# A change to a kernel

A Trainium2 kernel in raw Bass. Each change is traced through the code before it is run; then its result is given, and at the end why.

## The inputs

From the reference program:

~~~python
D_MODEL = 1024
BATCH = 1
SEQ = 256
DEPTH = 2
N_MIXERS = 2
N_CONV = (DEPTH + 1) // 2
N_NSA = DEPTH // 2
CONV_WIDTH = 31
HEAD_DIM = 64
N_HEADS = D_MODEL // HEAD_DIM
N_KV = 4
GROUP = N_HEADS // N_KV
CMP_BLOCK = 32
CMP_STRIDE = 16
CMP_HIDDEN = 256
SLC_BLOCK = 64
N_SEL = 16
WINDOW = 512
Q_BLOCK = 32
ROPE_THETA = 10000.0
NSA_IN = N_HEADS * HEAD_DIM + 6 * N_KV * HEAD_DIM + 3 * N_HEADS
N_GROUPS = 4
EXPERTS_PER_GROUP = 8
N_EXPERTS = N_GROUPS * EXPERTS_PER_GROUP
EXPERT_TOPK = 2
D_EXPERT = 512
EXPERT_BLOCK = 256
PLE_DIM = 256
EPS = 1e-6
NEG = -1e30
kernel_name = "hybrid_conv_nsa_hmoe_ple"
_drawn_inputs = setup_inputs
def setup_inputs(seed: int = 0) -> dict:
    key = jax.random.key(seed)
    ks = iter(jax.random.split(key, 40))
    D, F = D_MODEL, D_EXPERT
    def nrm(shape, fan_in):
        return jax.random.normal(next(ks), shape, jnp.float32) * (fan_in ** -0.5)
    def gain(shape):
        return 1.0 + 0.02 * jax.random.normal(next(ks), shape, jnp.float32)
    def small(shape, s=0.02):
        return s * jax.random.normal(next(ks), shape, jnp.float32)
    x = jax.random.normal(next(ks), (BATCH, SEQ, D), jnp.float32)
    p = jax.random.normal(next(ks), (DEPTH, BATCH, SEQ, PLE_DIM), jnp.float32)
    offset = jax.random.randint(next(ks), (BATCH, 1), 0, 1024, dtype=jnp.int32)
    positions = (offset + jnp.arange(SEQ, dtype=jnp.int32)[None, :]).astype(jnp.int32)
    return {
        "x": x, "p": p, "positions": positions,
        "g_mix": gain((DEPTH, D)), "g_ffn": gain((DEPTH, D)), "g_ple": gain((DEPTH, D)),
        "conv_w_pw1": nrm((N_CONV, D, 2 * D), D), "conv_b_pw1": small((N_CONV, 2 * D)),
        "conv_w_dw": nrm((N_CONV, CONV_WIDTH, D), CONV_WIDTH), "conv_b_dw": small((N_CONV, D)),
        "conv_ln_g": gain((N_CONV, D)), "conv_ln_b": small((N_CONV, D)),
        "conv_w_pw2": nrm((N_CONV, D, D), D), "conv_b_pw2": small((N_CONV, D)),
        "nsa_w_in": nrm((N_NSA, D, NSA_IN), D),
        "nsa_q_norm": gain((N_NSA, HEAD_DIM)), "nsa_k_norm": gain((N_NSA, 3, HEAD_DIM)),
        "nsa_cmp_pe": small((N_NSA, 2, CMP_BLOCK, HEAD_DIM), 0.1),
        "nsa_cmp_w1": nrm((N_NSA, 2, CMP_BLOCK * HEAD_DIM, CMP_HIDDEN), CMP_BLOCK * HEAD_DIM),
        "nsa_cmp_w2": nrm((N_NSA, 2, CMP_HIDDEN, HEAD_DIM), CMP_HIDDEN),
        "nsa_w_out": nrm((N_NSA, N_HEADS * HEAD_DIM, D), N_HEADS * HEAD_DIM),
        "moe_w_rg": nrm((DEPTH, D, N_GROUPS), D), "moe_b_rg": small((DEPTH, N_GROUPS), 0.01),
        "moe_w_re": nrm((DEPTH, D, N_EXPERTS), D), "moe_b_re": small((DEPTH, N_EXPERTS), 0.01),
        "moe_w_gate": nrm((DEPTH, N_EXPERTS, D, F), D), "moe_w_up": nrm((DEPTH, N_EXPERTS, D, F), D),
        "moe_w_down": nrm((DEPTH, N_EXPERTS, F, D), F),
        "ple_w_proj": nrm((DEPTH, PLE_DIM, D), PLE_DIM), "ple_w_gate": nrm((DEPTH, D, D), D),
    }
def setup_inputs(seed=0):
    import zlib
    import numpy as np
    out = dict(_drawn_inputs(seed))
    spreads = {}
    factors = {'g_ple': 8.0, 'nsa_q_norm': 8.0, 'nsa_k_norm': 8.0, 'moe_b_rg': 2.769, 'moe_b_re': 4.107}
    for name, (base, spread) in spreads.items():
        noise = np.random.default_rng([zlib.crc32(name.encode()), seed]).standard_normal(out[name].shape)
        drawn = base * np.exp(spread * noise) if base else spread * noise
        out[name] = __import__('jax').numpy.asarray(drawn.astype(out[name].dtype))
    for name, factor in factors.items():
        out[name] = (out[name] * factor).astype(out[name].dtype)
    return out
~~~

## The kernel

This version passes the check below. Parts that the changes do not touch are left out, as marked.

~~~python
from contextlib import ExitStack
import numpy as np
import concourse.bass as bass
from concourse import mybir
ALU = mybir.AluOpType
ACT = mybir.ActivationFunctionType
F32 = mybir.dt.float32
I32 = mybir.dt.int32
U32 = mybir.dt.uint32
AX = mybir.AxisListType
P = 128
DEPTH = 2
D = 1024
T = 256
NT = T // P
KD = D // P
# ... lines 17 to 20 left out
NG, NE, NEG_E = 4, 32, 8
# ... lines 22 to 26 left out
NEG = -1e30
# ... lines 28 to 49 left out
def build(nc, x, p, positions, g_mix, g_ffn, g_ple, conv_w_pw1, conv_b_pw1, conv_w_dw, conv_b_dw,
# ... lines 51 to 53 left out
    with ExitStack() as ctx:
# ... lines 55 to 58 left out
        PS = ctx.enter_context(nc.psum_tensor("PS", [P, 8, 512], F32))
# ... lines 60 to 62 left out
        hn = sb("hn", [P, NT, D])
# ... lines 64 to 66 left out
        ones = sb("ones", [P, P])
        upper = sb("upper", [P, P])
# ... lines 69 to 71 left out
        wr = sb("wr", [P, DEPTH, KD, NG + NE])
        rowb = sb("rowb", [P, DEPTH * (NG + NE)])
# ... lines 74 to 77 left out
        iote = sb("iote", [P, 32])
# ... lines 79 to 98 left out
        sel = [carve(64).rearrange("p (t s) -> p t s", t=2) for _ in range(2)]
# ... lines 100 to 114 left out
        S4 = carve(4).rearrange("p (t a) -> p t a", t=2)
# ... lines 116 to 121 left out
        dg = rt(8).rearrange("p (t e) -> p t e", t=2)
        eg = rt(8).rearrange("p (t e) -> p t e", t=2)
        cg = rt(8).rearrange("p (t e) -> p t e", t=2)
        og = rt(8).rearrange("p (t e) -> p t e", t=2)
        lm = rt(64).rearrange("p (t e) -> p t e", t=2)
        top = rt(16).rearrange("p (t n) -> p t n", t=2)
        at2 = rt(4).rearrange("p (k t) -> p k t", k=2)
        dd2 = rt(128).rearrange("p (k t e) -> p k t e", k=2, t=2)
        O12 = rt(128).rearrange("p (k t e) -> p k t e", k=2, t=2)
        Cc = rt(64).rearrange("p (t e) -> p t e", t=2)
        excmp = rt(8)[:, 0:7]
        sm = rt(32).rearrange("p (n t) -> p n t", t=2)
# ... lines 134 to 195 left out
        cT = hn[:, :, :].rearrange("p t (k q) -> p (t k) q", q=T)
        S = ring[:, 1, :]
# ... lines 198 to 209 left out
        qT = hn[:, :, :].rearrange("p t (k q) -> p (t k) q", q=T)
# ... lines 211 to 226 left out
        c_pool, c_dve, c_act = sem("c_pool"), sem("c_dve"), sem("c_act")
# ... lines 228 to 236 left out
        rt_mm, rt_d, rt_e, rt_c, rt_pf, rt_s, rt_row, row_dve, row_act, tab_ok = [
            sem(s) for s in ("rt_mm", "rt_d", "rt_e", "rt_c", "rt_pf", "rt_s", "rt_row", "row_dve",
                             "row_act", "tab_ok")]
        sel_ok, wT_ok, wT_free = sem("sel_ok"), sem("wT_ok"), sem("wT_free")
# ... lines 241 to 264 left out
        def _(sp):
# ... lines 266 to 271 left out
            def expert(L, e, s, used=None, held=None):
                if used is not None:
# ... lines 274 to 277 left out
                if used is not None:
# ... lines 279 to 281 left out
            def experts(L):
# ... lines 283 to 303 left out
                if L == 0:
                    sp.wait_ge(pp_mm, 4)
                    for i, v in enumerate((nsa_q_norm[0:1, :], nsa_k_norm[0, 1:2, :], nsa_k_norm[0, 2:3, :], nsa_k_norm[0, 0:1, :])):
                        sp.dma_start(gn[:, i, :], v.broadcast_to([P, DH])).then_inc(rot_in, 16)
                    sp.dma_start(invb, inv_freq.broadcast_to([P, DH // 2])).then_inc(rot_in, 16)
# ... lines 309 to 321 left out
            sp.dma_start(bpw2, conv_b_pw2.broadcast_to([P, D])).then_inc(x_in, 16)
# ... lines 323 to 346 left out
                sp.dma_start(dense(b), cols(nsa_w_in[0], n)).then_inc(in_in[n], 16)
            sp.wait_ge(pl_mm, 3)
            sp.dma_start(dense(WB[0]), cols(nsa_w_in[0], 1)).then_inc(in_in[1], 16)
            sp.wait_ge(pl_mm, 4)
            sp.dma_start(WB[1].rearrange("p (j n) -> p j n", j=16),
                         nsa_cmp_w1[0, 0].rearrange("(j p) n -> p j n", p=P)).then_inc(w2_in[0], 16)
            sp.wait_ge(h_dve, H_DVE[3])
            sp.dma_start(wgate3, nsa_w_in[0].rearrange("(k p) n -> p k n", p=P)[:, :, 2560:2608]).then_inc(gate_in, 16)
            sp.wait_ge(xp_mm, 2)
            sp.dma_start(WB[2].rearrange("p (j n) -> p j n", j=16),
                         nsa_cmp_w1[0, 1].rearrange("(j p) n -> p j n", p=P)).then_inc(w2_in[1], 16)
            sp.wait_ge(q_mm, 4)
            sp.dma_start(dense(WB[0]), cols(nsa_w_out[0], 0)).then_inc(in_in[0], 16)
            sp.wait_ge(c1_mm, 1)
            sp.dma_start(dense(WB[1]), cols(nsa_w_out[0], 1)).then_inc(in_in[1], 16)
            expert(1, 0, 0)
            sp.wait_ge(c1_mm, 1)
            down_load(1, HELD + 2, WB[2], held_in)
            down_load(1, 1, R1[2], dn_in[1])
            sp.wait_ge(o_mm, 8)
            gate_up_load(1, 1, R1[1], 1, gu_in[1])
            gate_up_load(1, HELD + 7, ppw[:, :], 1, held_in)
            sp.wait_ge(out_mm, 7)
            gate_up_load(1, HELD, WB[0], 0, held_in)
            sp.wait_ge(out_mm, 8)
            gate_up_load(1, 1, R1[0], 0, gu_in[1])
            gate_up_load(1, HELD + 1, WB[1], 1, held_in)
            experts(1)
            for t in range(NT):
                sp.wait_ge(h_dve, H_DVE[6] - 2 + 2 * t)
                sp.dma_start(out[0, t * P:(t + 1) * P, :], h[:, t, :]).then_inc(out_st, 16)
# ... lines 378 to 384 stand in the diff
                for k in range(KD):
                    if after_moe and k % 2 == 0:
                        pe.wait_ge(h_act if k % 4 else h_dve, (H_ACT if k % 4 else H_DVE)[a] - 1 + k // 4)
                    if late_tile and k % 4 == 0:
                        pe.wait_ge(h_dve, H_DVE[a] - 1 + k // 4)
                    i = pe.transpose(PS[:, 4 + 2 * t + k // 4, (k % 4) * P:(k % 4 + 1) * P],
# ... lines 391 to 396 stand in the diff
                for k in range(KD):
                    if a is not None:
                        xnT_ready(a, k, t)
                    i = pe.matmul(PS[:, bank, :], lhs[:, k, t * P:(t + 1) * P], w[:, k, :],
                                  start=start and k == 0, stop=(k == KD - 1))
                i.then_inc(done, 1)
            def embedding(L):
                pe.wait_ge(emb_in, 32 * (L + 1))
                for c in range(2):
                    for t in range(NT):
                        i = pe.transpose(PS[:, 6, (2 * c + t) * P:(2 * c + t + 1) * P], pin[:, t, c * P:(c + 1) * P], ident[:, :])
                i.then_inc(ptr, 1)
                pe.wait_ge(pT_ok, L + 1)
                for b in range(4):
                    t, n = b // 2, b % 2
                    if b == 3:
                        pe.wait_ge(pp_ok, 4 * L + 1)
                    for c in range(2):
                        i = pe.matmul(PS[:, EMB_BANKS[b], :], pT2[:, c, t * P:(t + 1) * P],
                                      wproj[:, c, 512 * n:512 * (n + 1)], start=(c == 0), stop=(c == 1))
                    i.then_inc(pp_mm, 1)
                pe.wait_ge(pp_ok, 4 * (L + 1))
# ... lines 419 to 431 stand in the diff
                    i.then_inc(rt_mm, 1)
            pe.wait_ge(const_ok, 1)
            pe.wait_ge(vec_in, 16)
            pe.transpose(PS[:, 0, 0:ROW_FFN], prow[0:ROW_FFN, 0:P], ident[0:ROW_FFN, 0:ROW_FFN]).then_inc(vtr, 1)
            def tap_columns():
                pe.wait_ge(wdw_in, 16)
                for c in range(KD):
                    i = pe.transpose(PS[:, 2, c * TAPS:(c + 1) * TAPS], wdw_rows[:, c * P:(c + 1) * P],
                                     ident[0:TAPS, 0:TAPS])
                i.then_inc(vtr, 1)
            norm_T(0, 0)
            norm_T(0, 1)
            def vec_columns():
                pe.wait_ge(vec2_in, 16 * N_VEC2)
                pe.transpose(PS[:, 3, 0:NROWS], prow[0:NROWS, 0:P], ident[0:NROWS, 0:NROWS]).then_inc(vtr, 1)
            def taps(c):
                pe.wait_ge(dg_ok, c + 1)
                if c >= 2:
                    pe.wait_ge(conv_ok, c - 1)
                pe.wait_ge(xst_act, c + 2)
                for m in range(RUNS):
                    for q in range(4):
                        i = pe.matmul(PS[32 * q:32 * q + 32, 4 + c % 2, 0:T], dgb[c % 2][:, q, m, :],
                                      xst[c % 2][:, q, STACK * m:STACK * m + T], start=(m == 0), stop=(m == RUNS - 1))
                i.then_inc(tap_mm, 1)
            def pivot_sum():
                pe.wait_ge(conv_ok, 1)
                pe.matmul(PS[:, 6, T:2 * T], ones[:, :], cT[:, 0, :], start=True, stop=True).then_inc(lnmm, 1)
            for c in range(KD):
                part = (0, 1, 2, 2, 3, 3, 3, 3)[c]
                pe.wait_ge(pw1_in[part], 32)
# ... lines 463 to 484 left out
            fillers(2, dense(PW2[0])[:, 0, :])
            pe.wait_ge(ln_acc, 2 * (KD - 4))
            pe.matmul(PS[:, 6, 0:T], ones[:, :], lsum[:, 0, :], start=True, stop=False)
            pe.matmul(PS[:, 7, 0:T], ones[:, :], lsum[:, 1, :], start=True, stop=False)
            for c in range(KD - 3, KD - 1):
                pe.wait_ge(conv_ok, c + 1)
                pe.matmul(PS[:, 6, 0:T], ones[:, :], cT[:, c, :], start=False, stop=False)
            taps(KD - 1)
            for c in range(KD - 3, KD - 1):
                pe.wait_ge(ln_sq, c + 1)
                i = pe.matmul(PS[:, 7, 0:T], ones[:, :], sqb[c % 2], start=False, stop=False)
# ... lines 496 to 498 left out
            pe.matmul(PS[:, 6, 0:T], ones[:, :], cT[:, KD - 1, :], start=False, stop=True).then_inc(lnmm, 1)
            pe.wait_ge(ln_sq, KD)
            pe.matmul(PS[:, 7, 0:T], ones[:, :], sqb[(KD - 1) % 2], start=False, stop=True).then_inc(lnmm, 1)
            fillers(4, dense(PW2[0])[:, 0, :])
            for t in range(NT):
                for n in range(2):
                    if t == 0:
                        pe.wait_ge(w2_in[n], 16)
                    if (t, n) == (1, 1):
                        norm_T(1, 0)
# ... lines 509 to 513 left out
            def gather(lhs, between=None):
                for t in range(NT):
                    if t == 1 and between is not None:
                        between()
                    rows = hn[:, t, :].rearrange("q (p j c) -> q j p c", j=4, c=2)
                    for j in range(4):
                        i = pe.matmul(PS[32 * j:32 * j + 32, BGX, 0:Q4].rearrange("q (p c) -> q p c", c=2), lhs[:, t, :], rows[:, j],
                                      start=(t == 0), stop=(t == NT - 1))
                return i
            def xg_T():
                for c in range(2):
                    i = pe.transpose(PS[:, BGX, Q4 + P * c:Q4 + P * (c + 1)], xg[:, c::2], ident[:, :])
                return i
            def gate_up(s, xT):
                for k in range(8):
                    for j in range(4):
                        w = w_gu(s)[:, j // 2, :, :]
                        i = pe.matmul(PS[32 * j:32 * j + 32, BGU, 0:256].rearrange("q (p c) -> q p c", c=2), xT[:, k, :],
                                      w[:, k, :].rearrange("q (p h c) -> q h p c", h=2, c=2)[:, j % 2],
                                      start=(k == 0), stop=(k == 7))
                return i
            def h_T():
                pe.sem_inc(pe_step, 1)
                for c in range(2):
                    i = pe.transpose(PS[:, BHT, 64 * c:64 * (c + 1)], hh[64:128, c::2], ident[64:128, 64:128])
                return i
            def down(s):
                for q in range(4):
                    f, c = q // 2, q % 2
                    for j in range(4):
                        i = pe.matmul(PS[32 * j:32 * j + 32, BY, 0:Q4], hT[:, c, 32 * f:32 * f + 32],
                                      w_dn(s)[:, f, c, Q4 * j:Q4 * (j + 1)], start=(q == 0), stop=(q == 3))
                return i
            def scatter(w):
                for t in range(NT):
                    for j in range(4):
                        i = pe.matmul(PS[:, ACC + j, 256 * t:256 * (t + 1)], w[32 * j:32 * j + 32, t * P:(t + 1) * P],
                                      ysb[32 * j:32 * j + 32, :], start=False, stop=False, skip_group_check=True)
# ... lines 552 to 577 stand in the diff
                def extra_rounds():
                    pe.wait_ge(rt_c, 2 * L + 2)
                    pe.matmul(PS[0:1, 4, 320:352], extc[0:32, :], upper[0:32, 0:32], start=True, stop=True)
                    pe.matmul(PS[0:1, 4, 384:416], extc[0:32, :], ident[0:32, 0:32], start=True, stop=True).then_inc(rt_row, 1)
# ... lines 582 to 592 stand in the diff
                rows(W4, 7).then_inc(rt_row, 1)
                pe.reg_mov(later_pass, 0)
                hints = {0: first_hint}
                def one_expert(it, s):
                    n = it * 2 + (s + NE * L + 1)
                    gi = it * 2 + (s + g0 + 2)
                    ld = it * 16 + 16 * (NE // 2 * L + 1)
                    e = it * 2 + s
                    pe.wait_ge(tab_ok, L + 1)
                    more = pe.value_load(tab[0:1, 0, bass.ds(e, 1)], min_val=0, max_val=7)
                    to_main = pe.br_cond(more < 1, on_true=f"main_{L}_{s}", on_false=f"surplus_{L}_{s}")
                    if s == 1:
                        to_main.branch_hint(hints[1])
                    with nc.body(f"surplus_{L}_{s}", valid_engines=[pe.engine]):
                        before = pe.value_load(tab[0:1, 1, bass.ds(e, 1)], min_val=0, max_val=64)
                        pe.wait_ge(xgT_ok, gi - 1)
                        pe.wait_ge(row_act, L + 1)
                        pe.wait_ge(row_dve, L + 1)
                        pe.wait_ge(acc_ok, 4 * (L + 1))
                        pe.sem_inc(pe_step, 1)
                        with pe.Fori(0, more) as r:
                            c = before + r + 1
                            pe.wait_ge(X["x_sel"], c)
                            gather(xsel).then_inc(X["x_ga"], 1)
                            pe.wait_ge(X["x_xg"], c)
                            xg_T().then_inc(X["x_xt"], 1)
                            pe.wait_ge(X["x_xgT"], c)
                            pe.wait_ge(gu_in[s], ld * 2)
                            gate_up(s, xxgT).then_inc(X["x_gu"], 1)
                            pe.wait_ge(X["x_h"], c)
                            h_T().then_inc(X["x_ht"], 1)
                            pe.wait_ge(X["x_hT"], c)
# ... lines 625 to 637 left out
                    pe.wait_ge(sel_ok, it * 2 + (s + (NE + 2) * L + 2))
                    gather(sel[1 - s]).then_inc(ga_mm, 1)
# ... lines 640 to 661 left out
                norm_T(a + 1, 0)
                for t in range(NT):
                    for n in range(2):
                        pe.wait_ge(ple_in[n], 16 * (L + 1))
                        if (t, n) == (1, 1) and L == 0:
                            norm_T(3, 0)
                        tokens_out(dense(WB[n]), 2 * n + t, t, pl_mm, a + 1)
                        if (t, n) == (0, 0):
                            norm_T(a + 1, 1)
# ... lines 671 to 674 left out
            for t in range(NT):
                for s in range(2):
                    pe.wait_ge(in_in[3 + s], 16)
                    bk = 2 + t if s == 0 else 4 + t
                    tokens_out(dense(R0[s]), bk, t, kv_mm, 3)
                    if (t, s) == (0, 0):
                        norm_T(3, 1)
# ... lines 682 to 722 left out
            def mlp_ends():
# ... lines 724 to 727 left out
                for c in range(2):
                    for g in range(4):
                        for q in range(4):
                            i = pe.matmul(PS[32 * q:32 * q + NC_, 5, 256 + 64 * g:256 + 64 * g + 64], h1T[:, c, 64 + NC_ * g:64 + NC_ * (g + 1)],
                                          w2c[:, 1, c, :], start=(c == 0 and g == 0), stop=(c == 1), skip_group_check=True)
# ... lines 733 to 782 left out
            def pv(hp):
# ... lines 784 to 788 left out
                for s in range(2):
                    for kb in range(2):
                        for i_ in range(2):
                            o = i_ * 768 + s * 384
                            rhs = pT[:, hp % 2, o:o + 256] if kb == 0 else pT[:, hp % 2, o + 256:o + 384]
                            pe.matmul(PS[64 * i_:64 * i_ + 64, 7, 128 * kb:256], vv[:, kb, s, 64 * g:64 * g + 64], rhs,
                                      start=(s == 0 and kb == 0), stop=False, skip_group_check=True)
                for i_ in range(2):
                    hd = 2 * hp + i_
                    r = slice(32 * (hd % 4), 32 * (hd % 4) + NC_)
                    i = pe.matmul(PS[64 * i_:64 * i_ + 64, 7, 0:256], vcr[r, g, :], PcT[r, hd // 4, :],
                                  start=False, stop=True, skip_group_check=True)
# ... lines 801 to 834 left out
            for t in range(NT):
                for n in range(2):
                    pe.wait_ge(in_in[n], 32)
                    if (t, n) == (1, 1):
                        norm_T(4, 0)
# ... lines 840 to 842 left out
        def _(pool):
            g = nc.gpsimd
            own = [0]
            def link(i):
                own[0] += 1
                i.then_inc(c_pool, 1)
                pool.wait_ge(c_pool, own[0])
            link(g.memset(nhalf[:, :], -0.5))
            link(g.memset(ident[:, :], 0.0))
            link(g.affine_select(out=ident[:, :], in_=ident[:, :], compare_op=ALU.not_equal, fill=1.0, base=0,
                                 pattern=[[-1, P]], channel_multiplier=1))
            link(g.memset(ones[:, :], 1.0))
            link(g.affine_select(out=upper[:, :], in_=ones[:, :], compare_op=ALU.is_gt, fill=0.0, base=0,
                                 pattern=[[1, P]], channel_multiplier=-1))
            link(g.memset(cmask[:, :, :], 0.0))
            link(g.affine_select(out=cmask[:, 1, :], in_=cmask[:, 1, :], compare_op=ALU.is_ge, fill=NEG, base=0,
# ... lines 859 to 865 left out
            def rsqrt(n, x):
                pool.wait_ge(var_ok, n)
                g.tensor_tensor(x, x, nhalf[0:x.shape[0], 0:1].broadcast_to(list(x.shape)), ALU.pow).then_inc(rs_ok, 1)
            def build_sel(c32, to, count, base, ok):
                for t in range(NT):
                    for k in range(2):
                        i = g.tensor_scalar(eq4[:, t, k, :], c32, S4[:, t, k:k + 1], None, ALU.is_equal)
# ... lines 873 to 875 left out
            def build_wT(cc, to, count, base, ok):
                g.tensor_scalar(eqr, srow, cc, None, ALU.is_equal).then_inc(count, 1)
# ... lines 878 to 881 left out
            def moe(L):
# ... lines 883 to 891 left out
                with pool.Fori(0, NE // 2) as it:
                    for s in range(2):
# ... lines 894 to 919 left out
                        build_sel(cur32, sel[s], c_bsel, it * 4 + (2 * s + (2 * NE + 1) * L + 2), sel_ok)
# ... lines 921 to 929 left out
            link(g.tensor_scalar(iote[:, :], iot[:, :], 256.0, None, ALU.mult))
            link(g.tensor_scalar(diot[:, :], iot[:, :], -1.0, float(NE), ALU.mult, ALU.add))
            g.tensor_scalar(thr[:, :], iot[:, 1:8], float(SLOTS), None, ALU.mult).then_inc(const_ok, 1)
            link(g.tensor_scalar(stk[:, :], iot[:, :], colp[:, 0:1], None, ALU.is_equal))
# ... lines 934 to 944 left out
            for c in range(KD):
# ... lines 946 to 948 left out
                g.tensor_tensor(dgb[c % 2], stk[:, :].unsqueeze(1).unsqueeze(1).broadcast_to(shape),
                                wst[:, :, c, :].unsqueeze(3).broadcast_to(shape), ALU.mult).then_inc(dg_ok, 1)
# ... lines 951 to 962 left out
            for t in range(NT):
                for m, f in ((mka, NEG), (mk1, 0.0)):
# ... lines 965 to 979 left out
        def _(act):
            own = [0]
            def link(i):
                own[0] += 1
                i.then_inc(c_act, 1)
                act.wait_ge(c_act, own[0])
            def square_sum(a):
# ... lines 987 to 992 left out
                nc.scalar.activation(hn[:, 1, :], h[:, 1, :], ACT.Square, accum_out=rstd[:, 0, 1:2]).then_inc(ssq_ok, 1)
            def scale_half(a):
                act.wait_ge(rs_ok, RS_BEFORE[a] + 2)
                nc.scalar.activation(hn[:, 1, :], h[:, 1, :], ACT.Copy, scale=rstd[:, 1, 1:2]).then_inc(hn_act, 1)
# ... lines 997 to 1004 left out
            def router_loads(L):
                fill2(wr[:, L, :, 0:NG], moe_w_rg[L].rearrange("(k p) n -> p k n", p=P))
                fill2(wr[:, L, :, NG:], moe_w_re[L].rearrange("(k p) n -> p k n", p=P))
                fill2(rowb[:, 36 * L:36 * L + NG], moe_b_rg[L:L + 1, :].broadcast_to([P, NG]))
                fill2(rowb[:, 36 * L + NG:36 * (L + 1)], moe_b_re[L:L + 1, :].broadcast_to([P, NE]))
# ... lines 1010 to 1025 left out
            def vec_load(r, v, done):
                rows = v.shape[0] * v.shape[1] // P
                act.dma_start(prow[r:r + rows, 0:P], v.rearrange("l (r c) -> (l r) c", c=P)).then_inc(done, 16)
# ... lines 1029 to 1083 left out
            def moe(L):
# ... lines 1085 to 1089 left out
                act.wait_ge(rt_d, 2 * L + 1)
                nc.scalar.activation(eg, dg, ACT.Exp).then_inc(rt_e, 1)
                act.wait_ge(rt_d, 2 * L + 2)
                nc.scalar.activation(sm[:, 4, :], sm[:, 3, :], ACT.Exp).then_inc(rt_e, 1)
# ... lines 1094 to 1096 left out
                act.wait_ge(rt_row, 3 * L + 3)
# ... lines 1098 to 1136 left out
                for t in range(NT):
                    for n in range(2):
                        act.wait_ge(pl_mm, 4 * L + 2 * t + n + 1)
                        act.wait_ge(rs_ok, RS_BEFORE[a + 1] + t + 1)
                        nc.scalar.activation(hn[:, t, 512 * n:512 * (n + 1)], PS[:, 2 * n + t, :], ACT.Sigmoid,
# ... lines 1142 to 1166 left out
            for t in range(NT):
                for n in range(2):
# ... lines 1169 to 1171 left out
                    own[0] += 1
                act.wait_ge(c_act, own[0])
# ... lines 1174 to 1223 left out
        def _(dve):
            v = nc.vector
            own = [0]
            def link(i):
                own[0] += 1
                i.then_inc(c_dve, 1)
                dve.wait_ge(c_dve, own[0])
            def bc(ap, dims):
                return ap.broadcast_to(dims)
            def square_sum(a):
# ... lines 1234 to 1237 left out
                link(v.tensor_tensor_reduce(hn[:, 0, :], h[:, 0, :], h[:, 0, :], 1.0, 0.0, ALU.mult, ALU.add, rstd[:, 0, 0:1]))
# ... lines 1239 to 1241 left out
            def scale_half(a):
                dve.wait_ge(rs_ok, RS_BEFORE[a] + 1)
                v.tensor_scalar(hn[:, 0, :], h[:, 0, :], rstd[:, 1, 0:1], None, ALU.mult).then_inc(hn_dve, 1)
            def xnT_copy(a, row, t):
                dve.wait_ge(tr_ok, 4 * a + 2 * t + 1)
                v.tensor_tensor(xnT[:, 0:4, t * P:(t + 1) * P], PS[:, 4 + 2 * t, :].rearrange("p (k q) -> p k q", k=4),
                                bc(vecT[:, row:row + 4].unsqueeze(2), [P, 4, P]), ALU.mult).then_inc(xt_dve, 1)
# ... lines 1249 to 1271 left out
            for c in range(KD):
# ... lines 1273 to 1291 left out
                for w in range(DVE_TAPS):
# ... lines 1293 to 1301 left out
                    i.then_inc(c_dve, 1)
                    own[0] += 1
                    if w >= 1:
                        dve.wait_ge(c_dve, own[0] - 1)
                    if (c, w) == (KD - 1, 9):
                        taps_out(KD - 2)
                dve.wait_ge(c_dve, own[0])
                link(v.tensor_tensor(cT[:, c, :], cT[:, c, :], accb, ALU.add))
            taps_out(KD - 1)
            dve.wait_ge(lnmm, 3)
            dve.wait_ge(conv_ok, KD)
            dve.wait_ge(ln_c, 3)
            msq = npv
            link(v.tensor_scalar(mu, PS[:, 6, 0:T], 1.0 / D, None, ALU.mult))
            link(v.tensor_tensor(msq, mu, mu, ALU.mult))
            link(v.tensor_scalar(msq, msq, -EPS, None, ALU.add))
            dve.wait_ge(lnmm, 4)
            v.scalar_tensor_tensor(out=var, in0=PS[:, 7, 0:T], scalar=1.0 / D, in1=msq, op0=ALU.mult, op1=ALU.subtract).then_inc(root_in, 1)
            for c in range(KD):
                v.tensor_tensor(cT[:, c, :], cT[:, c, :], mu, ALU.subtract).then_inc(ln_c, 1)
                if c == 1:
                    dve.wait_ge(root_ok, 1)
                    link(v.reciprocal(var[:, 0:P], var[:, 0:P]))
                if c >= 1:
                    for k in ((0, 1) if c == 1 else (c,)):
                        dve.wait_ge(ln_c, k + 4)
                        v.tensor_tensor(cT[:, k, 0:P], cT[:, k, 0:P], var[:, 0:P], ALU.mult).then_inc(ln_r, 1)
            link(v.reciprocal(var[:, P:], var[:, P:]))
            for c in range(KD):
                v.tensor_tensor(cT[:, c, P:], cT[:, c, P:], var[:, P:], ALU.mult).then_inc(ln_r, 1)
            def add_mixer(L, t):
                for n in range(2):
# ... lines 1334 to 1345 stand in the diff
                                       PS[:, BGX, Q4:Q4 + 256].rearrange("p (c j s) -> p j c s", c=2, j=4),
                                       bc(gain, [P, 4, 2, SLOTS]), ALU.mult)
            def hmul():
                return v.tensor_tensor(hh[64:128, :], PS[64:128, BGU, 0:256], gs[64:128, :], ALU.mult)
            def hT_copy():
                return v.tensor_copy(hT, PS[:, BHT, 0:128].rearrange("p (c s) -> p c s", c=2))
            def moe(L):
                a = 3 * L + 1
                if L == 0:
                    dve.wait_ge(x_in, 32)
                    dve.wait_ge(hn_act, 1)
                    for t in range(NT):
                        v.tensor_tensor(h[:, t, :], h[:, t, :], bpw2, ALU.add).then_inc(hb_ok, 1)
                    dve.wait_ge(hb_ok, 2)
                add_mixer(L, 0)
                if L == 0:
                    dve.wait_ge(silu_ok, 2 * KD)
                square_sum(a)
                scale_half(a)
                xnT_copy(a, ROW_FFN + 8 * L, 0)
                add_mixer(L, 1)
                dve.wait_ge(ssq_ok, a + 1)
                mean_square(1)
                xnT_copy(a, ROW_FFN + 8 * L, 1)
                dve.wait_ge(const_ok, 2)
                dve.wait_ge(rt_mm, L + 1)
                R = PS[:, BGU, 0:128].rearrange("p (t e) -> p t e", t=2)
                dve.wait_ge(rs_ok, RS_BEFORE[a] + 2)
# ... lines 1374 to 1386 stand in the diff
                dve.wait_ge(c_dve, own[0])
                for t in range(NT):
                    v.max_index(top_at[:, t, :], top[:, t, :], lm[:, t, :]).then_inc(c_dve, 1)
                    own[0] += 1
                dve.wait_ge(c_dve, own[0])
                link(v.tensor_copy(at2, top_at[:, :, 0:2].rearrange("p t k -> p k t")))
# ... lines 1393 to 1429 stand in the diff
                    v.tensor_copy(tab[0:1, 1, :], PS[0:1, 4, 320:352])
                    dve.wait_ge(c_dve, own[0])
                    link(v.tensor_tensor(xtot[0:1, :], xtot[0:1, :], PS[0:1, 4, 415:416], ALU.add))
                else:
                    v.tensor_scalar(tab[0:1, 1, :], PS[0:1, 4, 320:352], xtot[0:1, 0:1], None, ALU.add)
# ... lines 1435 to 1441 stand in the diff
                    n = it * 2 + (s + NE * L + 1)
                    gi = it * 2 + (s + g0 + 2)
                    e = it * 2 + s
                    more = dve.value_load(tab[0:1, 0, bass.ds(e, 1)], min_val=0, max_val=7)
                    with dve.If(more > 0):
                        before = dve.value_load(tab[0:1, 1, bass.ds(e, 1)], min_val=0, max_val=64)
                        with dve.Fori(0, more) as r:
                            c = before + r + 1
                            dve.wait_ge(X["x_xt"], c)
                            xgT_copy(xxgT, L).then_inc(X["x_xgT"], 1)
                            dve.wait_ge(X["x_sil"], c)
                            hmul().then_inc(X["x_h"], 1)
                            dve.wait_ge(X["x_ht"], c)
                            hT_copy().then_inc(X["x_hT"], 1)
                    dve.wait_ge(sil_ok, n)
                    hmul().then_inc(h_ok, 1)
                    dve.wait_ge(ht_mm, n)
                    hT_copy().then_inc(hT_ok, 1)
                    dve.wait_ge(xt_mm, gi)
                    xgT_copy(xgT, L).then_inc(xgT_ok, 1)
                with dve.Fori(0, HELD // 2 - 1) as it:
                    for s in range(2):
                        expert_steps(it, s)
                m = HELD // 2
                expert_steps(m - 1, 0)
                dve.wait_ge(held_in, 96 * (L + 1))
                dve.wait_ge(gu_mm, NE * L + HELD - 1)
                v.tensor_copy(R0[0], WB[0]).then_inc(gu_in[0], 16)
                expert_steps(m - 1, 1)
                dve.wait_ge(gu_mm, NE * L + HELD)
                v.tensor_copy(R1[1], WB[1]).then_inc(gu_in[1], 16)
# ... lines 1473 to 1509 left out
                for t in range(NT):
                    for n in range(2):
# ... lines 1512 to 1515 left out
                        gsl = hn[:, t, 512 * n:512 * (n + 1)]
# ... lines 1517 to 1525 left out
            def reduce_angles(ang, k):
                link(v.tensor_scalar(k, k, MAGIC, None, ALU.add))
                link(v.tensor_scalar(k, k, MAGIC, None, ALU.subtract))
                for part in TWO_PI:
                    link(v.scalar_tensor_tensor(out=ang, in0=k, scalar=-part, in1=ang, op0=ALU.mult, op1=ALU.add))
            def trig_args():
# ... lines 1532 to 1537 left out
                for rows, dst, k, pos in ((P, trig[:, 0], trk[:, 0], posf[:, 0:1]), (P, trig[:, 1], trk[:, 1], posf[:, 1:2]),
                                          (60, tc2, kc2, posf[0:60, 2:3])):
                    v.tensor_scalar(dst, bc(invb[0:rows, :].unsqueeze(1), [rows, 2, DH // 2]), pos, None, ALU.mult).then_inc(c_dve, 1)
                    own[0] += 1
                dve.wait_ge(c_dve, own[0])
# ... lines 1543 to 1550 left out
            def gain_tables(dst, tr, gains, n):
                def g(lo):
                    x = gains[:, lo:lo + 32]
                    return bc(x.unsqueeze(1), [P, n, 32]) if n else x
                for f, lo, gl in ((0, 0, 0), (0, 32, 32), (1, 32, 0)):
                    v.tensor_tensor(dst(f, lo), tr(f), g(gl), ALU.mult).then_inc(c_dve, 1)
                    own[0] += 1
                v.scalar_tensor_tensor(out=dst(1, 0), in0=tr(1), scalar=-1.0, in1=g(32), op0=ALU.mult, op1=ALU.mult).then_inc(c_dve, 1)
                own[0] += 1
            def all_tables():
# ... lines 1561 to 1565 left out
                dve.wait_ge(c_dve, own[0])
# ... lines 1567 to 1577 left out
            def stream_blocks():
# ... lines 1579 to 1581 left out
                for s in range(2):
                    v.tensor_copy(xpT[:, s, :, :], PS[:, s, :].rearrange("p (g m) -> p g m", g=4)).then_inc(xpt_ok, 1)
                    dve.wait_ge(xpt_ok, s + 1)
                    for b in range(2):
                        x3 = xpT[:, s, :, 8 * b:8 * b + 8 * NC_].rearrange("p g (n j) -> p j g n", j=8)
                        i = v.tensor_tensor(Bc[:, s, 480 * b:480 * b + 480].rearrange("p (j g n) -> p j g n", j=8, g=4), x3,
                                            bc(peT[:, s, 8 * b:8 * b + 8].unsqueeze(2).unsqueeze(3), [P, 8, NKV, NC_]), ALU.add)
                    i.then_inc(B_ok, 1)
            for i_, (t, lo, n) in enumerate(((0, 16, 8), (1, 16, 8), (0, 0, 16), (1, 0, 16))):
# ... lines 1591 to 1599 left out
                link(v.tensor_tensor(x_, x_, bc(ssn[:, 24:24 + n].unsqueeze(2), [P, n, 64]), ALU.mult))
                for m, lo2, nn in (((0, 0, 16),) if lo == 0 else ((1, 16, 4), (2, 20, 4))):
                    x_ = raw[:, t, lo2:lo2 + nn, :]
                    tA = bc(tcos[:, t, 0, m, :].unsqueeze(1), [P, nn, 64])
                    dst = rotq[:, t, :, :] if m == 0 else rotk[:, t, 4 * (m - 1):4 * m, 0, :]
                    tmp = rot_tmp[:, 0:64 * nn].rearrange("p (m e) -> p m e", m=nn)
                    v.tensor_tensor(dst, x_, tA, ALU.mult).then_inc(c_dve, 1)
                    for f in range(2):
                        i = v.tensor_tensor(tmp[:, :, 32 * f:32 * f + 32], x_[:, :, 32 * (1 - f):32 * (1 - f) + 32],
                                            bc(tcos[:, t, 1, m, 32 * f:32 * f + 32].unsqueeze(1), [P, nn, 32]), ALU.mult)
                        i.then_inc(c_dve, 1)
                    own[0] += 3
                    dve.wait_ge(c_dve, own[0])
# ... lines 1613 to 1629 left out
            def maxes(hp):
# ... lines 1631 to 1633 left out
                for i_ in range(2):
                    for t in range(NT):
                        for s in range(2):
# ... lines 1637 to 1639 left out
                            v.tensor_tensor_reduce(Pb[hp % 3][:, i_, 256 * t + w * s:256 * t + w * (s + 1)],
                                                   PS[:, 2 * t + i_, w * s:w * (s + 1)], mk, 1.0, NEG, ALU.add, ALU.max,
# ... lines 1642 to 1692 left out
            i = v.tensor_tensor(Pc[:, :, :, 0:NC_], PS[:, 7, :].rearrange("p (t m n) -> p t m n", t=NT, m=HEADS)[:, :, :, 0:NC_],
                                bc(mka.unsqueeze(2), [P, NT, HEADS, NC_]), ALU.add)
# ... lines 1695 to 1698 left out
            v.tensor_tensor(pc3, pc3, bc(cst[:, 0, :].unsqueeze(2), [P, 32, NC_]), ALU.subtract).then_inc(sc_d, 1)
# ... lines 1700 to 1706 left out
            link(v.tensor_tensor(pc3, pc3, bc(cst[:, 2, :].unsqueeze(2), [P, 32, NC_]), ALU.mult))
            v.tensor_tensor(Pc[:, :, :, 0:NC_], Pc[:, :, :, 0:NC_], bc(mk1.unsqueeze(2), [P, 2, 16, NC_]), ALU.mult).then_inc(sc_d, 1)
# ... lines 1709 to 1740 left out
~~~

## The check

Each version is built for the chip and then run in the instruction-level simulator with its race detector on. The run must end, and the outputs must be finite and agree with the reference within bounds. A version can fail by a data race, a semaphore race, a deadlock, NaN or inf, wrong values, a read of memory that it has not written, or a refusal by the build. The simulator fills memory that was never written with NaN and refuses most reads of bytes that still belong to an earlier tile. The race detector takes semaphore waits and drains, with what follows from them, as order. Queue order serves between TensorE's matmuls and transposes, except in the row-tile case below; on another engine it does not order a compute instruction's write after an earlier compute instruction's read, whatever the distance. It also counts as data races, when nothing orders them, two engines on one PSUM bank and 32-partition quadrant, reads included; two matmuls from different row tiles of one tiling mode into one bank and quadrant; and two Pool instructions in which different Q7 cores both read or both write the same 16 partitions, the cores being counted from each operand's start partition. A wait on an engine's compute instruction covers its earlier compute instructions. Most reads of SBUF or PSUM bytes last written under another tensor's name are refused, padding included.

## Change 1, to the kernel above

~~~diff
--- before.py
+++ after.py
@@ -378,7 +378,7 @@
             sp.wait_ge(out_st, 16 * NT)
         @block.tensor
         def _(pe):
-            def norm_T(a, t):
+            def norm_T(a, t, between=None):
                 after_moe, late_tile = a in (2, 5), a in (1, 4) and t == 1
                 if not (after_moe or late_tile):
                     pe.wait_ge(hn_act if t else hn_dve, HN_AT[a])
@@ -391,6 +391,8 @@
                                      (h if after_moe or late_tile else hn)[:, t, k * P:(k + 1) * P], ident[:, :])
                     if k % 4 == 3:
                         i.then_inc(tr_ok, 1)
+                    if k == 3 and between is not None:
+                        between()
             def xnT_ready(a, k, t):
                 pe.wait_ge(xt_dve if k < 4 else xt_act, 2 * a + t + 1)
             def tokens_out(w, bank, t, done, a=None, lhs=xnT, start=True):
@@ -419,13 +421,13 @@
             def fillers(count, columns):
                 for _ in range(count):
                     pe.matmul(PS[:, 0, :], ident[:, :], columns, start=True, stop=True)
-            def router_product(L, t):
+            def router_product(L, t, ks=range(KD)):
                 a = 3 * L + 1
                 o = PS[:, BGU, 64 * t:64 * t + 36]
-                if t == 0:
+                if t == 0 and ks[0] == 0:
                     xnT_ready(a, 0, 0)
                     pe.matmul(o, ones[0:1, :], rowb[0:1, 36 * L:36 * (L + 1)], start=True, stop=False)
-                for k in range(KD):
+                for k in ks:
                     xnT_ready(a, k, t)
                     i = pe.matmul(o, xnT[:, k, t * P:(t + 1) * P], wr[:, L, k, :], start=(t == 1 and k == 0), stop=(k == KD - 1))
                 if t == 1:
@@ -552,26 +554,23 @@
                 return i
             def moe(L):
                 a = 3 * L + 1
-                norm_T(a, 1)
                 pe.wait_ge(misc_in, 16 * N_MISC)
-                router_product(L, 0)
+                norm_T(a, 1, between=lambda: router_product(L, 0, range(2)))
+                router_product(L, 0, range(2, KD))
                 router_product(L, 1)
-                fillers(3, hn[:, 0, 0:512])
+                fillers(2, hn[:, 0, 0:512])
                 pe.wait_ge(const_ok, 2)
                 for t in range(NT):
-                    pe.matmul(PS[:, 6, 32 * t:32 * t + 32], ones[0:1, :], iote[0:1, :], start=True, stop=False)
-                    if t == 0:
-                        pe.wait_ge(rt_c, 2 * L + 1)
-                    if t == 1:
-                        pe.matmul(PS[:, 6, 32:64], ones[:, :], Cc[:, 0, :], start=False, stop=False)
-                    i = pe.matmul(PS[:, 6, 32 * t:32 * t + 32], upper[:, :], Cc[:, t, :], start=False, stop=True)
-                i.then_inc(rt_pf, 1)
+                    pe.matmul(PS[:, 6, 32 * t:32 * t + 32], ones[0:1, :], iote[0:1, :], start=True, stop=False, skip_group_check=True)
+                pe.wait_ge(rt_c, 2 * L + 1)
+                pe.matmul(PS[:, 6, 0:64], upper[:, :], Cc.rearrange("p t e -> p (t e)"), start=False, stop=False, skip_group_check=True)
+                pe.matmul(PS[:, 6, 32:64], ones[:, :], Cc[:, 0, :], start=False, stop=True, skip_group_check=True).then_inc(rt_pf, 1)
                 for t in range(NT):
                     i = pe.matmul(PS[0:32, 4, 256:257], Cc[:, t, :], ones[:, 0:1], start=(t == 0), stop=(t == NT - 1))
                 i.then_inc(rt_pf, 1)
-                def rows(v, bk):
-                    for t in range(NT):
-                        for s in range(2):
+                def rows(v, bk, which=range(2)):
+                    for s in which:
+                        for t in range(NT):
                             i = pe.matmul(PS[:, bk, (2 * s + t) * P:(2 * s + t + 1) * P],
                                           v[:, t, s:s + 1].broadcast_to([P, P]), ident[:, :], start=True, stop=True)
                     return i
@@ -582,11 +581,12 @@
                 g0 = (NE + 1) * L
                 pe.wait_ge(xt_act, 2 * a + 2)
                 pe.wait_ge(rt_s, 2 * L + 1)
-                rows(S4, 6).then_inc(rt_row, 1)
+                rows(S4, 6, range(1))
                 first_hint = pe.mark_branch_hint_location()
                 pe.wait_ge(hn_act, HN_AT[a])
                 pe.wait_ge(sel_ok, (NE + 2) * L + 1)
                 gather(sel[0], between=extra_rounds).then_inc(ga_mm, 1)
+                rows(S4, 6, range(1, 2)).then_inc(rt_row, 1)
                 pe.wait_ge(xg_ok, g0 + 1)
                 xg_T().then_inc(xt_mm, 1)
                 pe.wait_ge(rt_s, 2 * L + 2)
@@ -1334,12 +1334,12 @@
                     dve.wait_ge(out_mm, 4 * L + 2 * t + n + 1)
                     hs = h[:, t, 512 * n:512 * (n + 1)]
                     v.tensor_tensor(hs, PS[:, 2 * n + t, :], hs, ALU.add).then_inc(h_dve, 1)
-            def first_of(vals, mx_, onehot, key, n):
+            def all_but_first_of(vals, mx_, onehot, key, n):
                 link(v.tensor_reduce(mx_, vals, AX.X, ALU.max))
                 link(v.tensor_tensor(onehot, vals, bc(mx_.unsqueeze(2), [P, 2, n]), ALU.is_equal))
                 link(v.tensor_tensor(onehot, onehot, bc(diot[:, 0:n].unsqueeze(1), [P, 2, n]), ALU.mult))
                 link(v.tensor_reduce(key, onehot, AX.X, ALU.max))
-                link(v.tensor_tensor(onehot, onehot, bc(key.unsqueeze(2), [P, 2, n]), ALU.is_equal))
+                link(v.tensor_tensor(onehot, onehot, bc(key.unsqueeze(2), [P, 2, n]), ALU.not_equal))
             def xgT_copy(dst, L):
                 gain = g8[:, L, :].rearrange("p (j c) -> p j c", c=2).unsqueeze(3)
                 return v.tensor_tensor(dst.rearrange("p (j c) s -> p j c s", c=2),
@@ -1374,13 +1374,10 @@
                 link(v.scalar_tensor_tensor(out=R[:, 1, 0:36], in0=R[:, 1, 0:36], scalar=rstd[:, 1, 1:2], in1=rowb[:, 36 * L:36 * (L + 1)],
                                             op0=ALU.mult, op1=ALU.add))
                 lg, le = R[:, :, 0:NG], R[:, :, NG:NG + NE]
-                first_of(lg, sm[:, 0, :], og, sm[:, 1, :], NG)
-                link(v.tensor_scalar(cg, og, -1.0, -NEG, ALU.add, ALU.mult))
-                for t in range(NT):
-                    grp = [P, NG, NEG_E]
-                    link(v.tensor_tensor(lm[:, t, :].rearrange("p (g e) -> p g e", g=NG), le[:, t, :].rearrange("p (g e) -> p g e", g=NG),
-                                         bc(cg[:, t, :].unsqueeze(2), grp), ALU.add))
-                v.tensor_tensor(dg, lg, bc(sm[:, 0, :].unsqueeze(2), [P, 2, NG]), ALU.subtract).then_inc(rt_d, 1)
+                all_but_first_of(lg, sm[:, 0, :], og, sm[:, 1, :], NG)
+                grp = [P, 2, NG, NEG_E]
+                link(v.scalar_tensor_tensor(out=lm.rearrange("p t (g e) -> p t g e", g=NG), in0=bc(og.unsqueeze(3), grp), scalar=NEG,
+                                            in1=le.rearrange("p t (g e) -> p t g e", g=NG), op0=ALU.mult, op1=ALU.add))
                 for t in range(NT):
                     v.max(top[:, t, :], lm[:, t, :]).then_inc(c_dve, 1)
                     own[0] += 1
@@ -1393,37 +1390,29 @@
                 link(v.tensor_tensor(O12.rearrange("p k t e -> p (k t) e"), bc(iot[:, :].unsqueeze(1), [P, 4, NE]),
                                      bc(at2.rearrange("p k t -> p (k t)").unsqueeze(2), [P, 4, NE]), ALU.is_equal))
                 v.tensor_tensor(Cc, O12[:, 0], O12[:, 1], ALU.add).then_inc(rt_c, 1)
+                v.tensor_tensor(dg, lg, bc(sm[:, 0, :].unsqueeze(2), [P, 2, NG]), ALU.subtract).then_inc(rt_d, 1)
                 v.tensor_tensor(sm[:, 3, :], top[:, :, 1], top[:, :, 0], ALU.subtract).then_inc(rt_d, 1)
                 dve.wait_ge(rt_pf, 2 * L + 1)
                 pf = PS[:, 6, 0:64].rearrange("p (t e) -> p t e", t=2)
-                for k in range(2):
-                    v.tensor_tensor(dd2[:, k], pf, O12[:, k], ALU.mult).then_inc(c_dve, 1)
-                    own[0] += 1
-                dve.wait_ge(c_dve, own[0])
+                link(v.tensor_tensor(dd2, bc(pf.unsqueeze(1), [P, 2, 2, NE]), O12, ALU.mult))
                 v.tensor_reduce(S4.rearrange("p t s -> p s t"), dd2, AX.X, ALU.add).then_inc(rt_s, 1)
                 dve.wait_ge(rt_s, 2 * L + 1)
                 for b, slots in enumerate((iot, iot256)):
-                    for t in range(NT):
-                        v.tensor_scalar(dd2[:, b, t, :], slots[:, :], S4[:, t, 1:2], None, ALU.is_equal).then_inc(c_dve, 1)
-                        own[0] += 1
-                    dve.wait_ge(c_dve, own[0])
-                    for t in range(NT):
-                        i = v.scalar_tensor_tensor(out=sel[b][:, t, :], in0=slots[:, :], scalar=S4[:, t, 0:1],
-                                                   in1=dd2[:, b, t, :], op0=ALU.is_equal, op1=ALU.add)
-                    i.then_inc(sel_ok, 1)
+                    link(v.tensor_tensor(dd2.rearrange("p k t e -> p (k t) e"), bc(slots[:, :].unsqueeze(1), [P, 4, NE]),
+                                         bc(S4.rearrange("p t s -> p (t s)").unsqueeze(2), [P, 4, NE]), ALU.is_equal))
+                    v.tensor_tensor(sel[b], dd2[:, :, 0, :], dd2[:, :, 1, :], ALU.add).then_inc(sel_ok, 1)
                     if b == 0:
                         dve.wait_ge(rt_pf, 2 * L + 2)
                         link(v.tensor_tensor(excmp[0:32, :], bc(PS[0:32, 4, 256:257], [32, 7]), thr[0:32, :], ALU.is_gt))
                         v.tensor_reduce(extc[0:32, :], excmp[0:32, :], AX.X, ALU.add).then_inc(rt_c, 1)
                         dve.wait_ge(rt_e, 2 * L + 2)
                         link(v.tensor_reduce(sm[:, 8, :], eg, AX.X, ALU.add))
-                        link(v.tensor_scalar(sm[:, 9, :], sm[:, 4, :], 1.0, None, ALU.add))
-                        link(v.tensor_tensor(sm[:, 8, :], sm[:, 8, :], sm[:, 9, :], ALU.mult))
+                        link(v.scalar_tensor_tensor(out=sm[:, 8, :], in0=sm[:, 4, :], scalar=1.0, in1=sm[:, 8, :], op0=ALU.add, op1=ALU.mult))
                         link(v.reciprocal(W4[:, :, 0], sm[:, 8, :]))
                         v.tensor_tensor(W4[:, :, 1], W4[:, :, 0], sm[:, 4, :], ALU.mult).then_inc(rt_s, 1)
                 g0 = (NE + 1) * L
                 dve.wait_ge(misc_in, 16 * N_MISC)
-                dve.wait_ge(rt_row, 3 * L + 2)
+                dve.wait_ge(rt_row, 3 * L + 1)
                 if L == 0:
                     v.tensor_copy(xtot[0:1, :], PS[0:1, 4, 351:352]).then_inc(c_dve, 1)
                     own[0] += 1
@@ -1435,7 +1424,7 @@
                 v.tensor_copy(tab[0:1, 0, :], PS[0:1, 4, 384:416]).then_inc(tab_ok, 1)
                 dve.wait_ge(xt_mm, g0 + 1)
                 xgT_copy(xgT, L).then_inc(xgT_ok, 1)
-                dve.wait_ge(rt_row, 3 * L + 1)
+                dve.wait_ge(rt_row, 3 * L + 2)
                 v.tensor_copy(srow, PS[:, 6, :].rearrange("p (a q) -> p a q", a=2)).then_inc(row_dve, 1)
                 dve.wait_ge(tab_ok, L + 1)
                 def expert_steps(it, s):
~~~

### Trace

1. Hunks in order.
- H1, H2: `norm_T` gains `between`, called after transpose k == 3.
- H3: `router_product` gains `ks`; the bias matmul runs only when `ks[0] == 0`. Bank BGU.
- H4a: `misc_in` wait moves up; router k = 0, 1 of tile 0 go inside `norm_T(a, 1)`; fillers 3 to 2.
- H4b: the prefix matmuls in bank 6 are reordered: both `iote` seeds first, then the `rt_c` wait, one 64-column `upper` matmul, one `ones` matmul; `skip_group_check=True` added. `rows` gains `which`, loop order s outer.
- H5: `rows(S4, 6)` is split around `gather`; the order of `rt_row` increments changes.
- H6: `first_of` becomes `all_but_first_of`, last op `not_equal`.
- H7: `cg` removed; `lm` made by one `scalar_tensor_tensor` on 4-D patterns; `dg` moves out.
- H8: `dg` after `Cc`; `dd2` in one op; `sel[b]` built through `dd2`; `sm[:, 8]` fused; `rt_row` wait 3L+2 to 3L+1.
- H9: `rt_row` wait before the `srow` copy 3L+1 to 3L+2.

2. H4b, bank 6, old order. t = 0: seed into 0:32 with `start=True`, then `upper @ Cc[:, 0]` with `stop=True`; that group is complete. t = 1: seed into 32:64 with `start=True`, then `ones @ Cc[:, 0]`, then `upper @ Cc[:, 1]`. The second start clears the bits of columns 0:32, but nothing is added there afterwards, so `pf[p, 0, e] = 256*e + prefix`.

3. H4b, new order. The loop now holds only `pe.matmul(PS[:, 6, 32 * t:32 * t + 32], ones[0:1, :], iote[0:1, :], start=True, ...)`.
- t = 0: bits of bank 6 cleared on all four quadrants (M = 128); columns 0:32 get `iote`, bits set.
- t = 1: `start=True` again. Does it spare columns 0:32? The Trainium skill, page "PSUM — Partial Sum Buffer", states that a first matmul clears the written-bits of the whole 2 KiB bank on the quadrants it writes, whichever columns it addresses, and that a later matmul without the flag overwrites where the bit is clear. Columns 0:32 keep `iote` as data with bits clear; 32:64 get `iote`, bits set.
- `pe.matmul(PS[:, 6, 0:64], upper[:, :], Cc.rearrange(...), start=False, ...)`: columns 0:32 are overwritten with the bare prefix; 32:64 accumulate.
- `ones @ Cc[:, 0]` accumulates onto 32:64.
MATMULs complete in program order by the same page, so this sequence holds on every schedule. Tile 1 is right; tile 0 loses the seed. The group check is switched off on all four matmuls by `skip_group_check=True`.

4. Size of the loss. `iote = iot * 256.0`. `S4[p, t, s]` is the sum over e of `pf * O12`. A tile-0 token routed to expert 5 as its third arrival should have S4 = 1282 and now has 2. `is_equal` against `iot` then puts it into a slot of `sel[0]`, expert 0's gather, and `build_sel` and `build_wT` for expert 5 compare against values it no longer matches. All 128 tile-0 tokens, except those truly routed to expert 0, lose their expert outputs, and expert 0's slots hold sums of several tokens. Those sums are finite additions of normalised rows. The loop counts in `tab` come from `PS[0:32, 4, 256:257]` through `extc`, which does not use bank 6, so trip counts and semaphore totals are unchanged and no index leaves its range. The result is finite and wrong.

5. H1 to H4a, PE order. `between` runs `xnT_ready(a, 0, 0)`: `xt_dve >= 2a + 1`, made by `xnT_copy(a, ..., 0)`, which needs `tr_ok >= 4a + 1` from `norm_T(a, 0)`, issued earlier. On DVE it precedes `add_mixer(L, 1)`; the k == 0 transpose of tile 1 already waited `h_dve` from `add_mixer(L, 1)`, so the wait is met. No cycle. Tile-1 transposes write banks 4 + 2 + k // 4 = 6, 7. Do they clear the open router group? BGU's value is in lines left out. `R` in BGU is read by the moved `dg` after `rt_c`, while PE writes banks 6, 4 and 0; under the old code fillers on bank 0 ran while DVE read BGU. Whether BGU is 6 or 7 is not printed: for 7, tile 1's transposes are read by the ACT copy while the router wrote columns 0:36 in the old code without a wait, which could not have passed; likewise for 6. The group survives.

6. Moved `dg` read of BGU. It now follows the `rt_c` increment, so PE writes gated only on `rt_c` are unordered with it: bank 6 (not BGU, step 5) and `PS[0:32, 4, 256:257]`. BGU = 4 would have put the old router write against the ACT or DVE read of tile 0's transposes only partly ordered; the value is left out, so no finding is made. Later BGU writes follow `rt_s >= 2L + 1`, which DVE increments after `dg`. `rt_d` order stays `dg` (2L+1), `sm[:, 3]` (2L+2), matching ACT's waits.

7. H6, H7 values. `og` is 0 for the first maximal group and 1 elsewhere; `og * NEG + le` equals the old `(og - 1) * 1e30 + le`. One PSUM input (`le`). The patterns have three free dims, [2, 4, 8], with a zero step in `in0`; the Trainium skill does not say how many dims `scalar_tensor_tensor` accepts, so a refusal is possible but not shown.

8. H8 values and order. `dd2[k, t, e] = pf[t, e] * O12[k, t, e]`, three free dims, one PSUM input, linked before the reduce. After `rt_s`, `dd2` index (k, t) holds `S4[t = k, s = t]`, so `dd2[:, :, 0, :] + dd2[:, :, 1, :]` sums over s per tile: correct. Write-after-read: for b = 0 the `rt_s` wait covers the reduce. For b = 1 the `dd2` write follows links issued after the `sel[0]` op, and a wait on a compute instruction covers its engine's earlier compute instructions. The fused `(sm4 + 1) * sm8` equals the old product.

9. H5, H9, `rt_row`. New increments: `extra_rounds` 3L+1, `rows(S4, 6, range(1, 2))` 3L+2, `rows(W4, 7)` 3L+3. DVE reads bank 4 after 3L+1 and bank 6 after 3L+2; ACT keeps 3L+3. All agree. `rows(S4, 6, range(1))` waits `rt_s`, which covers DVE's read of `pf`. Each `rows` matmul is a closed group on its own 128 columns. A Pool wait on `rt_row`, if any, lies in lines left out.

10. Weighing. The semaphore and order checks close on printed lines. A build refusal of the 4-D `scalar_tensor_tensor` would come first but is only possible. The lost seed of step 3 is certain on every schedule and gives finite, misrouted MoE outputs for half the tokens in both layers. The forecast is wrong values.

Verdict before the run: it gives wrong values (chance of passing: 4 in 100).

### Result

The version failed with a data race.

~~~text
PsumBankConflict: PSUM bank conflict (core 0): PE WRITE(PS) and the earlier DVE READ(PS) both use PSUM bank 4, partitions 0-31, and nothing orders them: the earlier instruction is DVE instruction #217 and engine PE is only synchronized with DVE instructions through #216.
Prior Instruction I-4761 : DVE TensorTensor out=[dt.float32@arena_set+2882:[[4384, 128], [1, 8]]] in=[dt.float32@PS_set+2048:[[4096, 128], [64, 2], [1, 4]], dt.float32@arena_set+3326:[[4384, 128], [1, 2], [0, 4]]] op=AluOpType.subtract  update:S[rt_d]++1
Current Instruction I-964 :  PE Matmult out=[dt.float32@PS_set+2304:[[4096, 32], [1, 1]]] in=[dt.float32@ones_set:[[128, 128], [1, 1]], dt.float32@arena_set+3254:[[4384, 128], [1, 32]]] start_tensor_calc=True stop_tensor_calc=False tile_size=(128, 32) tile_position=(0, 0) 
~~~

## Trying a fix

The earlier access is DVE #217, the subtract that writes `dg` and increments `rt_d`. It reads `lg` at offset 2048, which is bank 4 at 512 words a bank, so `BGU` is 4. The current access is the PE matmul into `PS[0:32, 4, 256:257]`, offset 2304. PE waits only for `rt_c`, carried by `Cc`, DVE #216. Change 1 moved `dg` behind `Cc`, so the wait no longer covers it; step 6 named both accesses but left `BGU` open. PE needs `rt_d >= 2L + 1` before the count matmuls. Waiting there, rather than moving `dg` back, leaves the bank 6 prefix free to start at `rt_c`. A second fault shows in print, the lost seed of step 3: the t = 1 `iote` matmul must not clear bank 6 again.

~~~diff
--- before.py
+++ after.py
@@ -562,8 +562,9 @@
                 pe.wait_ge(const_ok, 2)
                 for t in range(NT):
-                    pe.matmul(PS[:, 6, 32 * t:32 * t + 32], ones[0:1, :], iote[0:1, :], start=True, stop=False, skip_group_check=True)
+                    pe.matmul(PS[:, 6, 32 * t:32 * t + 32], ones[0:1, :], iote[0:1, :], start=(t == 0), stop=False, skip_group_check=True)
                 pe.wait_ge(rt_c, 2 * L + 1)
                 pe.matmul(PS[:, 6, 0:64], upper[:, :], Cc.rearrange("p t e -> p (t e)"), start=False, stop=False, skip_group_check=True)
                 pe.matmul(PS[:, 6, 32:64], ones[:, :], Cc[:, 0, :], start=False, stop=True, skip_group_check=True).then_inc(rt_pf, 1)
+                pe.wait_ge(rt_d, 2 * L + 1)
                 for t in range(NT):
                     i = pe.matmul(PS[0:32, 4, 256:257], Cc[:, t, :], ones[:, 0:1], start=(t == 0), stop=(t == NT - 1))
~~~

`rt_d` counts two increments a layer, `dg` first, so 2L + 1 covers #217. `dg` waits for nothing from PE after `Cc`, so no cycle arises. With `start=(t == 0)` the second seed finds its bits clear and overwrites, both seeds stay marked, and the prefixes add to them. The remaining risk is a fault in the left-out lines, such as a Pool or ACT wait tied to the old order of `rt_row`. That weighs less than the printed evidence. Chance of passing: 85 in 100.

The patched version passed the check.

The run confirms that the bank 4 conflict is gone and that the kernel's outputs agree; the patched version was not run on a chip. The patch cures the race and keeps `dg` behind `Cc`. It gives up the overlap of the count matmuls with `dg`; moving `dg` ahead of `Cc` would also order them. No run tested the seed edit alone, so its need rests on step 3, and it is not proven.

## Why change 1 failed

The rule is the message's and also stands in the Trainium skill, page "PSUM — Partial Sum Buffer": two engines must not use one bank and quadrant at once, even on disjoint columns. Before the change `dg` came ahead of `Cc`, and a wait on a compute instruction covers its engine's earlier compute instructions, so `pe.wait_ge(rt_c, 2 * L + 1)` held the count matmuls behind the read.

A chip may be exposed too: `dg` is the next DVE instruction after `Cc`, and the count matmuls wait only for `rt_c` and follow two bank 6 matmuls in PE's queue. No semaphore keeps the two accesses apart, and by that page an overlap raises a collision error and a colliding read mostly returns wrong data (not run).

The trace in hindsight. Step 6 named the pair, `dg` and `PS[0:32, 4, 256:257]`, then dropped it: "BGU = 4 would have put the old router write against the ACT or DVE read of tile 0's transposes only partly ordered". That is false. `xnT_copy` reads `PS[:, 4 + 2 * t, :]`, bank 4 for t = 0, on DVE, and `router_product` calls `xnT_ready(a, 0, 0)` before the bias matmul, which orders that write fully. The bias matmul reads no `xnT`, so the wait itself points to BGU = 4. So do the bank-4 columns 256, 320 and 384, which avoid the `0:256` used in BGU. The constant is not printed, but these lines made 4 the likely value.

"Later BGU writes follow `rt_s >= 2L + 1`" is false too: the `256:257` matmuls write that bank after `rt_c` alone. Step 10's "semaphore and order checks close on printed lines" overstated step 6, which had left this pair open. The race is met before outputs are compared, so the forecast of wrong values missed the result. The refusal that step 7 held possible did not come: the patched version keeps that `scalar_tensor_tensor` and passed.

To carry over. When a PSUM read moves behind the increment that releases TensorE, compare its bank and quadrant with every matmul output gated only by that increment, disjoint columns included. Where the bank is a named constant, narrow its value from the waits that guard its first write before closing the suspicion.
